# A change to a kernel

A Trainium2 kernel in Tile for eight cores. Each change is traced through the code before it is run; then its result is given, and at the end why.

## The inputs

From the reference program:

~~~python
D_MODEL = 2048
BATCH = 1
SEQ = 256
DEPTH = 2
N_EVEN = (DEPTH + 1) // 2
N_ODD = DEPTH // 2
D_FF = 256 * ((8 * D_MODEL + 3 * 256 - 1) // (3 * 256))
A_WIDTH = D_MODEL
A_CHUNK = 128
A_GROUP = 128
A_HEADS = A_WIDTH // A_GROUP
B_HEAD_DIM = 64
B_WIDTH = D_MODEL
B_HEADS = B_WIDTH // B_HEAD_DIM
B_GROUPS = 4
B_HPG = B_HEADS // B_GROUPS
B_STATE = 128
B_CONV = 4
B_CHUNK = 128
B_CONV_CH = B_WIDTH + 2 * B_GROUPS * B_STATE
AB_IN = 2 * A_WIDTH + B_WIDTH + B_CONV_CH + B_HEADS
AB_MIX = A_WIDTH + B_WIDTH
ATT_HEAD_DIM = 128
N_ATT_HEADS = D_MODEL // ATT_HEAD_DIM
D_HEADS = N_ATT_HEADS // 4
C_HEADS = N_ATT_HEADS - D_HEADS
C_WIDTH = C_HEADS * ATT_HEAD_DIM
D_WIDTH = D_HEADS * ATT_HEAD_DIM
CD_IN = 3 * (C_WIDTH + D_WIDTH)
CD_MIX = C_WIDTH + D_WIDTH
C_QBLOCK = 128
MOBA_BLOCK = 256
MOBA_TOPK = 3
MOBA_QSUB = 32
kernel_name = "hybrid_gmlp_ssd_stickbreak_moba_block"
~~~

The reference program's inputs, by name, type and shape, before any split over the cores:

~~~text
x: bfloat16 [1, 256, 2048]
c: bfloat16 [1, 2048]
norm_mix_g: bfloat16 [2, 2048]
norm_ffn_g: bfloat16 [2, 2048]
ada_w: bfloat16 [2, 2048, 12288]
ada_b: bfloat16 [2, 12288]
ffn_w_gate: bfloat16 [2, 2048, 5632]
ffn_w_up: bfloat16 [2, 2048, 5632]
ffn_w_down: bfloat16 [2, 5632, 2048]
ab_w_in: bfloat16 [1, 2048, 9248]
ab_w_out: bfloat16 [1, 4096, 2048]
gm_ln_g: bfloat16 [1, 2048]
gm_ln_b: bfloat16 [1, 2048]
gm_w_s: bfloat16 [1, 16, 128, 128]
gm_b_s: bfloat16 [1, 16, 128]
ssd_conv_w: bfloat16 [1, 4, 3072]
ssd_conv_b: bfloat16 [1, 3072]
ssd_dt_bias: bfloat16 [1, 32]
ssd_a_log: bfloat16 [1, 32]
ssd_d: bfloat16 [1, 32]
ssd_norm_g: bfloat16 [1, 2048]
cd_w_in: bfloat16 [1, 2048, 6144]
cd_w_out: bfloat16 [1, 2048, 2048]
moba_q_norm_g: bfloat16 [1, 128]
moba_k_norm_g: bfloat16 [1, 128]
~~~

## The kernel

This version passes the check below. Parts that the changes do not touch are left out, as marked.

~~~python
import numpy as np
import concourse.bass as bass
from concourse import mybir
BF = mybir.dt.bfloat16
F32 = mybir.dt.float32
ALU = mybir.AluOpType
AF = mybir.ActivationFunctionType
AX = mybir.AxisListType
G8 = [list(range(8))]
AXES = ("core_a", "core_b", "hbm")
D = 2048
EPS = 1e-6
NEG_BIG = -1e30
NAD = 4
SCALE = 128 ** -0.5
def input_shard_spec():
    return {
        "ffn_w_gate": (None, None, AXES),
        "ffn_w_up": (None, None, AXES),
        "ffn_w_down": (None, AXES, None),
        "cd_w_out": (None, AXES, None),
        "gm_w_s": (None, AXES, None, None),
# ... lines 23 to 33 left out
def kernel(tc, ins, outs):
# ... lines 35 to 37 left out
    es = ExitStack()
    with es:
# ... lines 40 to 44 left out
        def C(name, shape, dt=F32):
            return cst.tile(shape, dt, name=name)
        ALIAS = {"M": "w_t", "xtok": "wtt", "xc": "qk", "yo": "qksq", "lm": "sg",
                 "nsq": "sq", "vsq": "sq", "ysq": "sq", "yat": "ya", "xb": "yb", "fin": "vn"}
        ONE = {"sg", "e_t", "spt", "cbm", "w_t", "wtt", "qksq", "xw"}
        def W(name, shape, dt=F32):
            tag = ALIAS.get(name, name)
            return wk.tile(shape, dt, name=name, tag=tag, bufs=1 if tag in ONE else 2)
        def MM(name):
            return pmm.tile([128, 512], F32, name=name, tag="mm")
        def SM(name, shape=(128, 512), dt=F32):
            return psm.tile(list(shape), dt, name=name, tag="sm")
        pid = sp.partition_id()
        sp256 = sp.snap(pid * 256)
        sp128g = sp.snap((pid // 2) * 128)
        isd = pid // 6
        cdq = sp.snap(pid * 256 + isd * 3072)
        cdk = sp.snap(pid * 256 + isd * 2048)
        cdv = sp.snap(pid * 256 + isd * 1024)
        sp4 = sp.snap(pid * 4)
        last = []
        small = []
        def wdma(out, in_):
            i = sp.dma_start(out=out, in_=in_)
            if len(last) >= 3:
                tc.add_manual_dep(i.ins, last[-3].ins.name,
                                  mybir.DependencyInfo(mybir.DependencyClass.Sync, mybir.DependencyReason.DATA),
                                  reason="pace")
            last.append(i)
            for _ in range(2):
                if small:
                    small.pop(0)()
            return i
        def wa(name):
            return wp.tile([128, 2048], BF, name=name, tag="wa", bufs=14)
        def wd(name):
            return wp.tile([128, 2048], BF, name=name, tag="wd", bufs=NAD)
        def kview(w2d):
            return w2d.rearrange("(k p) n -> p k n", p=128)
# ... lines 84 to 91 left out
        def later(out, in_):
            small.append(lambda: sp.dma_start(out=out, in_=in_))
        V2 = C("V2", [12, 256], BF)
# ... lines 95 to 103 left out
        h4 = C("h4", [128, 12], BF)
# ... lines 105 to 119 left out
        SEL = C("SEL", [128, 8])
# ... lines 121 to 123 left out
        id_f = C("id_f", [128, 128])
# ... lines 125 to 129 left out
        tri2 = C("tri2", [128, 128])
        pool_e.affine_select(out=tri2[:], in_=ones_f[:], pattern=[[-1, 128]], compare_op=ALU.is_ge,
                             fill=0.0, base=0, channel_multiplier=1)
        id_b = C("id_b", [128, 128], BF)
# ... lines 134 to 140 left out
        L = {}
        def kview(w2d):
            return w2d.rearrange("(k p) n -> p k n", p=128)
        def load256(src, off, name, alloc):
            t = []
            for q in range(2):
                w = alloc(name)
                wdma(w[:].rearrange("p (k n) -> p k n", k=8), src[:, 8 * q:8 * q + 8, bass.ds(off, 256)])
                t.append(w)
            return t
        def ada_load(l, c):
            L["ada", l, c] = load256(kview(ins["ada_w"][l]), sp256 + c * 2048, "ada", wd)
        def gu_load(l):
            t = []
            gv = kview(ins["ffn_w_gate"][l])
            uv = kview(ins["ffn_w_up"][l])
            for q in range(8):
                w = wp.tile([128, 2, 1408], BF, name="wg", tag="wg", bufs=8)
                wdma(w[:, :, 0:704], gv[:, 2 * q:2 * q + 2, :])
                wdma(w[:, :, 704:1408], uv[:, 2 * q:2 * q + 2, :])
                t.append(w)
            L["gu", l] = t
        def down_load(l):
            t = []
            for i in range(6):
                w = wa("wdn")
                if i == 0:
                    wdma(w[64:128, :], ins["ffn_w_down"][l][0:64, :])
                else:
                    wdma(w[:], ins["ffn_w_down"][l][128 * i - 64:128 * i + 64, :])
                t.append(w)
            L["down", l] = t
        ada_load(0, 1)
        ada_load(0, 0)
        abw = kview(ins["ab_w_in"][0])
        L["v"] = load256(abw, sp256 + 2048, "abw", wa)
        L["xs"] = load256(abw, sp256 + 6144, "abw", wa)
        t = []
        for q in range(2):
            w = wa("abw")
            v = w[:].rearrange("p (k s n) -> p k s n", k=8, s=2)
            for s_ in range(2):
                wdma(v[:, :, s_, :], abw[:, 8 * q:8 * q + 8, bass.ds(sp128g + 8192 + 512 * s_, 128)])
            t.append(w)
        L["bc"] = t
        wdt = C("wdt", [128, 16, 4], BF)
        wdma(wdt[:], abw[:, :, bass.ds(sp4 + 9216, 4)])
        L["u"] = load256(abw, sp256, "abw", wa)
        L["z"] = load256(abw, sp256 + 4096, "abw", wa)
        L["about"] = []
        for kt in range(4):
            w = wa("abo")
            off = (2048 if kt >= 2 else 0) + 128 * (kt % 2)
            wdma(w[:], ins["ab_w_out"][0][bass.ds(sp256 + off, 128), :])
            L["about"].append(w)
        while small:
            small.pop(0)()
        for c in (2, 4, 3):
            ada_load(0, c)
        gu_load(0)
        down_load(0)
        ada_load(0, 5)
        for c in (1, 0, 2, 4, 3, 5):
            ada_load(1, c)
        cdw = kview(ins["cd_w_in"][0])
        L["k"] = load256(cdw, cdk + 1536, "cdw", wa)
        L["q"] = load256(cdw, cdq, "cdw", wa)
        L["vv"] = load256(cdw, cdv + 3072, "cdw", wa)
        L["cdout"] = []
        for i in range(2):
            w = wa("cdo")
            wdma(w[:], ins["cd_w_out"][0][128 * i:128 * i + 128, :])
            L["cdout"].append(w)
        gu_load(1)
        down_load(1)
        ugf, ug, rd, lnx, ybx = [], [], [], [], []
        for h in range(2):
            ugf.append(C(f"ug{h}", [128, 8, 130]))
            ug.append(ugf[h][:].bitcast(BF))
            rd.append(C(f"rd{h}", [128, 8, 256], BF))
            lnx.append(C(f"lnx{h}", [128, 8, 2]))
            ybx.append(C(f"ybx{h}", [128, 8, 1]))
        cc = es.enter_context(tc.collective(replica_groups=G8, sems=22,
                                            shared_outs=[t_[:] for t_ in ugf + rd + lnx + ybx]))
        es.enter_context(tc.manual_schedule(engines={mybir.EngineType.PE, mybir.EngineType.Pool}))
        sem_i = [0]
        def send(dst, src, **kw):
            s_ = cc.sems[sem_i[0]]
            sem_i[0] += 1
            inc = cc.remote_dma_broadcast_einops(dst, src, remote_sem=s_, **kw)
            cc.wait_inc(s_, inc, acquire=[dst])
        def weave(dense, *sides):
            sides = list(sides)
            for _ in dense:
                for g in list(sides):
                    if next(g, "end") == "end":
                        sides.remove(g)
        def drain(*gens):
            gens = list(gens)
            while gens:
                for g in list(gens):
                    if next(g, "end") == "end":
                        gens.remove(g)
        def seq(*gens):
            for g in gens:
                yield from g
        pc = SM("pc", [128, 512], BF)
        pe.transpose(pc[:, 0:16], cT[:], id_b[0:16, 0:16])
        cact = C("cact", [128, 16], BF)
        act.activation(out=cact[:], in_=pc[:, 0:16], func=AF.Silu)
        vec1 = C("vec1", [128, 2, 16])
        pv = SM("pv", [128, 512], BF)
        for j in range(2):
            pe.transpose(pv[:, 16 * j:16 * j + 16], V1[:, 128 * j:128 * j + 128], id_b[0:16, 0:16])
        dve.tensor_copy(out=vec1[:], in_=pv[:, 0:32].rearrange("p (j n) -> p j n", j=2))
        xo = C("xo", [128, 2, 256])
        for h in range(2):
            px = SM("px", [128, 512], BF)
            for j in range(2):
                pe.transpose(px[:, 128 * j:128 * j + 128], xt[:, h, 128 * j:128 * j + 128], id_b[:])
# ... lines 261 to 264 left out
        gate1 = C("gate1", [128, 2, 2, 2])
        def ada_mm(l, c):
            t = L["ada", l, c]
            ps = SM("pada")
            for j in range(2):
                for k in range(16):
                    pe.matmul(ps[:, j:j + 1], t[k // 8][:, (k % 8) * 256 + 128 * j:(k % 8) * 256 + 128 * j + 128],
                              cact[:, k:k + 1], start=(k == 0), stop=(k == 15))
                yield
            dve.tensor_tensor(out=mods[:, l, c, :].unsqueeze(2), in0=ps[:, 0:2].unsqueeze(2),
                              in1=vec1[:, :, 6 * l + c:6 * l + c + 1], op=ALU.add)
            w = 1 if c >= 3 else 0
            if c % 3 == 1:
                row = 12 + 2 * w + l
                dve.scalar_tensor_tensor(out=gsc[:, l, w, :].unsqueeze(2), in0=mods[:, l, c, :].unsqueeze(2), scalar=1.0,
                                         in1=vec1[:, :, row:row + 1], op0=ALU.add, op1=ALU.mult)
            elif c % 3 == 2:
                dve.tensor_scalar(out=gate1[:, l, w, :], in0=mods[:, l, c, :], scalar1=1.0, scalar2=None, op0=ALU.add)
        def norm_send(l, w, h):
            ts = slice(128 * h, 128 * h + 128)
            payf = W("pay", [128, 130])
            pay = payf[:].bitcast(BF)
            sq = W("nsq", [128, 2, 128], BF)
            dve.tensor_scalar(out=pay[:, 0:128], in0=xo[:, 0, ts], scalar1=gsc[:, l, w, 0:1], scalar2=None, op0=ALU.mult)
            act.activation(out=sq[:], in_=xo[:, :, ts], func=AF.Square)
            act.mul(out=pay[:, 129:257], in_=xo[:, 1, ts], mul=gsc[:, l, w, 1:2])
            for j in range(2):
                dve.tensor_copy(out=pay[:, 129 * j + 128:129 * j + 129], in_=mods[:, l, 3 * w, j:j + 1])
            yield
            ps = SM("pns")
            for j in range(2):
                pe.matmul(ps[:, 0:1], sq[:, j, :], onec[:, 0:1], start=(j == 0), stop=(j == 1))
            dve.tensor_copy(out=payf[:, 129:130], in_=ps[:, 0:1])
            send(ugf[h][:], payf[:], repeat="R p f -> S p R f")
        drain(ada_mm(0, 1))
        drain(ada_mm(0, 0))
        for h in range(2):
            drain(norm_send(0, 0, h))
        vec2 = C("vec2", [128, 2, 12])
        pv2 = SM("pv2", [128, 512], BF)
        for j in range(2):
            pe.transpose(pv2[:, 16 * j:16 * j + 12], V2[:, 128 * j:128 * j + 128], id_b[0:12, 0:12])
        dve.tensor_copy(out=vec2[:], in_=pv2[:, 0:32].rearrange("p (j n) -> p j n", j=2)[:, :, 0:12])
        cdiag = C("cdiag", [128, 4, 4, 128], BF)
        for t in range(4):
            for k in range(4):
                col = vec2[:, t, 1 + k:2 + k] if t < 2 else vec2[:, t - 2, 6 + k:7 + k]
                dve.tensor_scalar(out=cdiag[:, t, k, :], in0=id_b[:], scalar1=col, scalar2=None, op0=ALU.mult)
        def convb(t):
            return vec2[:, t, 5:6] if t < 2 else vec2[:, t - 2, 10:11]
        h4f = C("h4f", [128, 12])
        dve.tensor_copy(out=h4f[:], in_=h4[:])
        an = C("an", [128, 4])
        act.activation(out=an[:], in_=h4f[:, 4:8], func=AF.Exp)
        dve.tensor_scalar(out=an[:], in0=an[:], scalar1=-1.0, scalar2=None, op0=ALU.mult)
        dskip = C("dskip", [128, 4, 128], BF)
        for hd in range(4):
            dve.tensor_scalar(out=dskip[:, hd, :], in0=id_b[:], scalar1=h4f[:, 8 + hd:9 + hd], scalar2=None, op0=ALU.mult)
        wT = C("wT", [128, 2, 128], BF)
        def spatial():
            pw = SM("pw", [128, 512], BF)
            for j in range(2):
                pe.transpose(pw[:, 128 * j:128 * j + 128], gws[:, j, :], id_b[:])
            for j in range(2):
                dve.tensor_tensor(out=wT[:, j, :], in0=pw[:, 128 * j:128 * j + 128], in1=tri_f[:], op=ALU.mult)
            yield
        NEGF = C("NEGF", [128, 256])
        dve.memset(NEGF[:, 0:128], 0.0)
        dve.scalar_tensor_tensor(out=NEGF[:, 128:256], in0=id_f[:], scalar=SEL[:, 1:2], in1=tri2[:],
                                 op0=ALU.mult, op1=ALU.subtract)
        dve.tensor_scalar(out=NEGF[:, 128:256], in0=NEGF[:, 128:256], scalar1=1.0, scalar2=NEG_BIG,
                          op0=ALU.add, op1=ALU.mult)
        gqk = C("gqk", [128, 1])
        dve.tensor_tensor(out=gqk[:], in0=vec2[:, 0, 11:12], in1=vec2[:, 1, 11:12], op=ALU.mult)
        dve.tensor_scalar(out=gqk[:], in0=gqk[:], scalar1=SEL[:, 0:1], scalar2=SEL[:, 1:2], op0=ALU.mult, op1=ALU.add)
        def rsq_col(src_ap, n, scale, eps, name):
            t = W(name + "t", [128, n])
            dve.tensor_scalar(out=t[:], in0=src_ap, scalar1=scale, scalar2=eps, op0=ALU.mult, op1=ALU.add)
            r = W(name + "r", [128, n])
            pool_e.tensor_tensor(out=r[:], in0=t[:], in1=mhalf[:, 0:n], op=ALU.pow)
            return r
        def bc_diag(col):
            dg = W("dg", [128, 128])
            dve.tensor_scalar(out=dg[:], in0=id_f[:], scalar1=col, scalar2=None, op0=ALU.mult)
            return dg
        def bc_mm(dg):
            ps = SM("pbc")
            pe.matmul(ps[:, 0:128], ones_f[:], dg[:], start=True, stop=True)
            return ps
        def rs_begin(h):
            ss = W("nss", [128, 1])
            dve.tensor_reduce(out=ss[:], in_=ugf[h][:, :, 129:130].rearrange("p r o -> p (r o)"), axis=AX.X, op=ALU.add)
            r = rsq_col(ss[:], 1, 1.0 / D, EPS, "nr")
            return r, bc_diag(r[:])
        def rs_end(dg):
            ps = bc_mm(dg)
            bc = W("nbc", [128, 128])
            act.copy(out=bc[:], in_=ps[:, 0:128])
            return bc
        def mv(h, k, n=129):
            return ug[h][:, k // 2, 129 * (k % 2):129 * (k % 2) + n]
        def scaled(ps, n, bc):
            pv_ = ps[:, 0:129 * n].rearrange("p (n f) -> p n f", n=n)
            t = W("ev", [128, 3, 128])
            dve.tensor_tensor(out=t[:, 0:n, :], in0=pv_[:, :, 0:128], in1=bc[:].unsqueeze(1).broadcast_to([128, n, 128]),
                              op=ALU.mult)
            sh = W("evs", [128, 3])
            act.copy(out=sh[:, 0:n].unsqueeze(2), in_=pv_[:, :, 128:129])
            return t, sh
        def fin2(ps, bc, out, func=AF.Identity):
            t, sh = scaled(ps, 2, bc)
            for j in range(2):
                act.activation(out=out[:, j, :], in_=t[:, j, :], func=func, bias=sh[:, j:j + 1])
        def proj2(h, wt, name, out):
            ps = MM(name)
            for j in range(2):
                for k in range(16):
                    c0 = (k % 8) * 256 + 128 * j
                    pe.matmul(ps[:, 129 * j:129 * j + 129], wt[k // 8][:, c0:c0 + 128], mv(h, k),
                              start=(k == 0), stop=(k == 15))
                yield
            out.append(ps)
        def out_proj(h, kts, split):
            src = W("a2as", [128, 16, 128], BF)
            banks = [MM("po") for _ in range(4)]
            def mm(g, m, i):
                wt, mvv = kts[i]
                p0 = 64 if mvv.shape[0] == 64 else 0
                c0 = (4 * g + m) * 128
                pe.matmul(banks[g][:, 128 * m:128 * m + 128], wt[p0:128, c0:c0 + 128], mvv,
                          start=(i == 0 and (m == 0 or split == 0)), stop=(i == len(kts) - 1 and (m == 3 or split == 0)))
            for g in range(4):
                for m in range(4):
                    for i in range(split):
                        mm(g, m, i)
                if split:
                    yield
            for g in range(4):
                for m in range(4):
                    for i in range(split, len(kts)):
                        mm(g, m, i)
                o = src[:, 4 * g:4 * g + 4, :].rearrange("p a t -> p (a t)")
                if g % 2 == 0:
                    act.copy(out=o, in_=banks[g][:])
                else:
                    dve.tensor_copy(out=o, in_=banks[g][:])
                yield
            send(rd[h][:].rearrange("p r (j t) -> p r j t", j=2), src[:].rearrange("p (s j) t -> p s j t", j=2),
                 rearrange="R p S j t -> S p R j t")
        def resid(l, w, h):
# ... lines 415 to 421 left out
            yield
        def chain(l, w, h, delay):
            for _ in range(delay):
                yield
            yield from resid(l, w, h)
            yield from norm_send(l + w, 1 - w, h)
        S = [dict(), dict()]
        xraw = C("xraw", [128, 4, 259], BF)
        dve.memset(xraw[:, :, 0:3], 0.0)
        dtb2 = C("dtb2", [128, 4])
        def need(d, *keys):
            while not all(k in d for k in keys):
                yield
        def ab_v(h):
            s = S[h]
            s["r"], dg = rs_begin(h)
            o = []
            yield from proj2(h, L["v"], "pv1", o)
            s["bc"] = rs_end(dg)
            vT = W("vT", [128, 2, 128], BF)
            fin2(o[0], s["bc"], vT, AF.Gelu_apprx_tanh)
            vsq = W("vsq", [128, 2, 128], BF)
            act.activation(out=vsq[:], in_=vT[:], func=AF.Square)
            s["vT"], s["vsq"] = vT, vsq
        def ab_xs(h):
            o = []
            yield from proj2(h, L["xs"], "pxs", o)
            fin2(o[0], S[h]["bc"], xraw[:, 0:2, 3 + 128 * h:131 + 128 * h])
        def ab_bc(h):
            o = []
            yield from proj2(h, L["bc"], "pbc", o)
            fin2(o[0], S[h]["bc"], xraw[:, 2:4, 3 + 128 * h:131 + 128 * h])
        def ab_dt(h):
            s = S[h]
            pd = SM("pdt")
            if h == 0:
                for k in range(16):
                    pe.matmul(pd[:, 4:8], mv(0, k)[:, 128:129].broadcast_to([128, 128]), wdt[:, k, :],
                              start=(k == 0), stop=(k == 15))
                dve.tensor_tensor(out=dtb2[:], in0=pd[:, 4:8], in1=h4f[:, 0:4], op=ALU.add)
            for k in range(16):
                pe.matmul(pd[:, 0:4], mv(h, k, 128), wdt[:, k, :], start=(k == 0), stop=(k == 15))
            dtr = W("dtr", [128, 4])
            dve.scalar_tensor_tensor(out=dtr[:], in0=pd[:, 0:4], scalar=s["r"][:], in1=dtb2[:], op0=ALU.mult, op1=ALU.add)
            s["dtr"] = dtr
            yield
        def ab_u(h):
            o = []
            yield from proj2(h, L["u"], "pu", o)
            gu = W("guT", [128, 2, 128], BF)
            fin2(o[0], S[h]["bc"], gu, AF.Gelu_apprx_tanh)
            S[h]["gu"] = gu
        def ab_z(h):
            o = []
            yield from proj2(h, L["z"], "pz", o)
            sz = W("szT", [128, 2, 128], BF)
            fin2(o[0], S[h]["bc"], sz, AF.Silu)
            S[h]["sz"] = sz
        Ssb = C("Ssb", [128, 256], BF)
        def ssd(h):
            s = S[h]
            yield from need(s, "dtr")
            xc = W("xc", [128, 4, 128], BF)
            pcv = SM("pcv")
            for t in range(4):
                for k in range(4):
                    pe.matmul(pcv[:, 128 * t:128 * t + 128], cdiag[:, t, k, :], xraw[:, t, 128 * h + k:128 * h + k + 128],
                              start=(k == 0), stop=(k == 3))
            for t in range(4):
                act.activation(out=xc[:, t, :], in_=pcv[:, 128 * t:128 * t + 128], func=AF.Silu, bias=convb(t))
            BT, CT = xc[:, 2, :], xc[:, 3, :]
            dtr = s["dtr"]
            ab_ = W("dab", [128, 4])
            dve.scalar_tensor_tensor(out=ab_[:], in0=dtr[:], scalar=-1.0, in1=dtr[:], op0=ALU.mult, op1=ALU.min)
            act.activation(out=ab_[:], in_=ab_[:], func=AF.Exp)
            act.activation(out=ab_[:], in_=ab_[:], func=AF.Ln, bias=1.0)
            dt = W("dt", [128, 4])
            dve.scalar_tensor_tensor(out=dt[:], in0=dtr[:], scalar=0.0, in1=ab_[:], op0=ALU.max, op1=ALU.add)
            adt = W("adt", [128, 4])
            dve.tensor_tensor(out=adt[:], in0=dt[:], in1=an[:], op=ALU.mult)
            yield
            yield
            pa = SM("pa")
            pe.matmul(pa[:, 0:4], tri_f[:], adt[:], start=True, stop=True)
            acum = W("acum", [128, 4])
            dve.tensor_copy(out=acum[:], in_=pa[:, 0:4])
            pab = SM("pab")
            for hd in range(4):
                pe.matmul(pab[:, 128 * hd:128 * hd + 128], adt[:, hd:hd + 1].broadcast_to([128, 128]), tri_f[:],
                          start=True, stop=True)
            sg = W("sg", [128, 4, 128])
# ... lines 513 to 535 left out
            M = W("M", [128, 4, 128], BF)
# ... lines 537 to 539 left out
            if h == 0:
                xw = W("xw", [128, 4, 64], BF)
                dve.tensor_tensor(out=xw[:], in0=xtok[:, 0:256].rearrange("p (h c) -> p h c", h=4),
                                  in1=wst[:].unsqueeze(2).broadcast_to([128, 4, 64]), op=ALU.mult)
            yield
            yield
            py = SM("py")
            if h == 1:
                pyo = SM("pyo")
                pe.matmul(pyo[:, 0:256], CT, Ssb[:], start=True, stop=True)
                yo = W("yo", [128, 4, 64])
                dve.tensor_tensor(out=yo[:], in0=pyo[:, 0:256].rearrange("p (h c) -> p h c", h=4),
                                  in1=eac[:].unsqueeze(2).broadcast_to([128, 4, 64]), op=ALU.mult)
            for hd in range(4):
                cs = slice(64 * hd, 64 * hd + 64)
                pe.matmul(py[:, cs], M[:, hd, :], xtok[:, cs], start=True, stop=False)
                pe.matmul(py[:, cs], dskip[:, hd, :], xtok[:, cs], start=False, stop=True)
            ytok = W("ytok", [128, 256], BF)
            if h == 0:
                dve.tensor_copy(out=ytok[:], in_=py[:, 0:256])
                pst = SM("pst")
                pe.matmul(pst[:, 0:256], xtok[:, 256:384], xw[:].rearrange("p h c -> p (h c)"), start=True, stop=True)
                act.copy(out=Ssb[:], in_=pst[:, 0:256])
            else:
                dve.tensor_tensor(out=ytok[:], in0=py[:, 0:256], in1=yo[:].rearrange("p h c -> p (h c)"), op=ALU.add)
            yield
            yield from need(s, "sz")
            pyt = SM("pyt", [128, 512], BF)
            for j in range(2):
                pe.transpose(pyt[:, 128 * j:128 * j + 128], ytok[:, 128 * j:128 * j + 128], id_b[:])
            yz = W("yz", [128, 2, 128], BF)
            dve.tensor_tensor(out=yz[:], in0=pyt[:, 0:256].rearrange("p (j t) -> p j t", j=2), in1=s["sz"][:], op=ALU.mult)
            ysq = W("ysq", [128, 2, 128], BF)
            act.activation(out=ysq[:], in_=yz[:], func=AF.Square)
            yield
            pys = SM("pys")
            for j in range(2):
                pe.matmul(pys[:, 0:1], ysq[:, j, :], onec[:, 0:1], start=(j == 0), stop=(j == 1))
# ... lines 578 to 617 left out
            dve.tensor_tensor(out=ya[:], in0=pm[:, 0:256].rearrange("p (j t) -> p j t", j=2), in1=s["gu"][:], op=ALU.mult)
            s["ya"] = ya
        def yb_fin(h):
            s = S[h]
            yield from need(s, "yz")
            yield
            ss = W("yss", [128, 1])
            dve.tensor_reduce(out=ss[:], in_=ybx[h][:].rearrange("p r o -> p (r o)"), axis=AX.X, op=ALU.add)
            r = rsq_col(ss[:], 1, 1.0 / D, EPS, "yr")
            dg = bc_diag(r[:])
            yield
            ps = bc_mm(dg)
            yb = W("yb", [128, 2, 128], BF)
            for j in range(2):
                dve.scalar_tensor_tensor(out=yb[:, j, :], in0=s["yz"][:, j, :], scalar=vec2[:, j, 0:1], in1=ps[:, 0:128],
                                         op0=ALU.mult, op1=ALU.mult)
            s["yb"] = yb
        def ab_out(h):
            s = S[h]
            kts = [(L["about"][j], s["ya"][:, j, :]) for j in range(2)]
            kts += [(L["about"][2 + j], s["yb"][:, j, :]) for j in range(2)]
            yield from out_proj(h, kts, 2)
        acts = [None, None]
        def ffn_up(l, h):
            r, dg = rs_begin(h)
            bc = None
            sg = W("sgt", [128, 6, 128], BF)
            a = W("act", [128, 6, 128], BF)
            for tiles in ((0, 1, 2), (5, 6, 7), (3, 4), (8, 9, 10)):
                n = len(tiles)
                ps = MM("pgu")
                for i in range(n):
                    c0 = tiles[i] * 128
                    for k in range(16):
                        pe.matmul(ps[:, 129 * i:129 * i + 129], L["gu", l][k // 2][:, k % 2, c0:c0 + 128], mv(h, k),
                                  start=(k == 0), stop=(k == 15))
                    if i < n - 1:
                        yield
                if bc is None:
                    bc = rs_end(dg)
                t, sh = scaled(ps, n, bc)
                for i, c in enumerate(tiles):
                    if c <= 5:
                        act.activation(out=sg[64:128, c, :], in_=t[0:64, i, :], func=AF.Silu, bias=sh[0:64, i:i + 1])
                    if c <= 4:
                        act.activation(out=sg[0:64, c + 1, :], in_=t[64:128, i, :], func=AF.Silu, bias=sh[64:128, i:i + 1])
                    if c >= 5:
                        p0 = 64 if c == 5 else 0
                        dve.scalar_tensor_tensor(out=a[p0:128, c - 5, :], in0=t[p0:128, i, :], scalar=sh[p0:128, i:i + 1],
                                                 in1=sg[p0:128, c - 5, :], op0=ALU.add, op1=ALU.mult)
                yield
            acts[h] = a
        def ffn_down(l, h):
            kts = [(L["down", l][i], acts[h][64 if i == 0 else 0:128, i, :]) for i in range(6)]
            yield from out_proj(h, kts, 3)
        kall = C("kall", [128, 2, 256], BF)
        vtok = [C(f"vtok{h}", [128, 2, 128], BF) for h in range(2)]
        A = [dict(), dict()]
        def cd_proj(h):
            s = A[h]
            ts = slice(128 * h, 128 * h + 128)
            r, dg = rs_begin(h)
            o = []
            yield from proj2(h, L["k"], "pk", o)
            bc = rs_end(dg)
            qk = W("qk", [128, 4, 128], BF)
            fin2(o[0], bc, qk[:, 2:4, :])
            yield from proj2(h, L["q"], "pq", o)
            fin2(o[1], bc, qk[:, 0:2, :])
            sq = W("qksq", [128, 4, 128], BF)
            act.activation(out=sq[:], in_=qk[:], func=AF.Square)
            s["sq"], s["qk"] = sq, qk
            yield from proj2(h, L["vv"], "pvv", o)
            vr = W("vraw", [128, 2, 128], BF)
            fin2(o[2], bc, vr)
            s["vr"] = vr
        def attn(h):
# ... lines 695 to 715 left out
            K = 128 * (h + 1)
# ... lines 717 to 736 left out
            P = e
# ... lines 738 to 777 left out
        def cd_out(h):
            yield from out_proj(h, [(L["cdout"][i], A[h]["y"][:, i, :]) for i in range(2)], 0)
        def final(h, delay):
            for _ in range(delay):
                yield
            yield from resid(1, 1, h)
            xb = W("xb", [128, 2, 128], BF)
            dve.tensor_copy(out=xb[:], in_=xo[:, :, 128 * h:128 * h + 128])
            yield
            pf = SM("pfin", [128, 512], BF)
            for j in range(2):
                pe.transpose(pf[:, 128 * j:128 * j + 128], xb[:, j, :], id_b[:])
            fin = W("fin", [128, 128])
            act.copy(out=fin[:].bitcast(BF), in_=pf[:, 0:256])
            send(ugf[h][:, :, 0:128], fin[:], repeat="R p f -> S p R f")
            sp.dma_start(out=outs[0][0][128 * h:128 * h + 128, :].rearrange("p (r f) -> p r f", r=8),
                         in_=ug[h][:, :, 0:256])
        s0, s1, g0, g1 = ssd(0), ssd(1), gmlp(0), gmlp(1)
        y0, y1 = yb_fin(0), yb_fin(1)
        weave(seq(ab_v(0), ab_v(1), ab_xs(0), ab_bc(0), ab_dt(0), ab_xs(1), ab_bc(1), ab_dt(1), spatial(), ab_u(0), ab_z(0),
                  ab_u(1), ab_z(1)), g0, g1, s0, s1, y0, y1)
        drain(s0, g0, y0)
        weave(ab_out(0), s1, g1, y1)
        drain(ada_mm(0, 2), s1, g1, y1)
        drain(ab_out(1))
        drain(ada_mm(0, 4))
        drain(ada_mm(0, 3))
        drain(chain(0, 0, 0, 0))
        def ffn_stage(l, fill, n0, n1):
            weave(ffn_up(l, 0), chain(l, 0, 1, 1))
            weave(ffn_down(l, 0))
            weave(ffn_up(l, 1), n0, fill)
            drain(n0)
            weave(ffn_down(l, 1), fill)
            drain(fill)
        fill = seq(ada_mm(0, 5), *[ada_mm(1, c) for c in (1, 0, 2, 4, 3, 5)])
        ffn_stage(0, fill, chain(0, 1, 0, 6), None)
        a0, a1 = attn(0), attn(1)
        c1 = chain(0, 1, 1, 0)
        weave(cd_proj(0), a0)
        drain(c1)
        weave(cd_proj(1), a0, a1)
        drain(a0)
        weave(cd_out(0), a1)
        drain(a1)
        drain(cd_out(1))
        drain(chain(1, 0, 0, 0))
        ffn_stage(1, iter(()), final(0, 7), None)
        drain(final(1, 0))
~~~

## The check

Each version is built for the chip and then run in the instruction-level simulator with its race detector on. The run must end, and the outputs must be finite and agree with the reference within bounds. A version can fail by a data race, a semaphore race, a deadlock, NaN or inf, wrong values, a read of memory that it has not written, or a refusal by the build. The simulator fills memory that was never written with NaN and refuses most reads of bytes that still belong to an earlier tile. Tile gives a tile its slot at its first write; tiles of one tag take their slots in the order in which the code first writes them, while other ready work may be reordered; a deadlock over slots is found when the kernel is built. The race detector takes semaphore waits and drains, with what follows from them, as order. Queue order serves between TensorE's matmuls and transposes, except in the row-tile case below; on another engine it does not order a compute instruction's write after an earlier compute instruction's read, whatever the distance. It also counts as data races, when nothing orders them, two engines on one PSUM bank and 32-partition quadrant, reads included; two matmuls from different row tiles of one tiling mode into one bank and quadrant; and two Pool instructions in which different Q7 cores both read or both write the same 16 partitions, the cores being counted from each operand's start partition. A wait on an engine's compute instruction covers its earlier compute instructions. Most reads of SBUF or PSUM bytes last written under another tensor's name are refused, padding included.

## Change 1, to the kernel above

~~~diff
--- before.py
+++ after.py
@@ -64,14 +64,18 @@
         sp4 = sp.snap(pid * 4)
         last = []
         small = []
-        def wdma(out, in_):
+        def wdma(out, in_, cost=0.8):
             i = sp.dma_start(out=out, in_=in_)
-            if len(last) >= 3:
-                tc.add_manual_dep(i.ins, last[-3].ins.name,
-                                  mybir.DependencyInfo(mybir.DependencyClass.Sync, mybir.DependencyReason.DATA),
-                                  reason="pace")
-            last.append(i)
-            for _ in range(2):
+            tot = 0.0
+            for j in range(len(last) - 1, -1, -1):
+                tot += last[j][1]
+                if tot >= 2.9:
+                    tc.add_manual_dep(i.ins, last[j][0].ins.name,
+                                      mybir.DependencyInfo(mybir.DependencyClass.Sync, mybir.DependencyReason.DATA),
+                                      reason="pace")
+                    break
+            last.append((i, cost))
+            for _ in range(1):
                 if small:
                     small.pop(0)()
             return i
@@ -145,7 +149,9 @@
             t = []
             for q in range(2):
                 w = alloc(name)
-                wdma(w[:].rearrange("p (k n) -> p k n", k=8), src[:, 8 * q:8 * q + 8, bass.ds(off, 256)])
+                v = w[:].rearrange("p (k n) -> p k n", k=8)
+                for e in range(2):
+                    wdma(v[:, 4 * e:4 * e + 4, :], src[:, 8 * q + 4 * e:8 * q + 4 * e + 4, bass.ds(off, 256)])
                 t.append(w)
             return t
         def ada_load(l, c):
@@ -156,8 +162,8 @@
             uv = kview(ins["ffn_w_up"][l])
             for q in range(8):
                 w = wp.tile([128, 2, 1408], BF, name="wg", tag="wg", bufs=8)
-                wdma(w[:, :, 0:704], gv[:, 2 * q:2 * q + 2, :])
-                wdma(w[:, :, 704:1408], uv[:, 2 * q:2 * q + 2, :])
+                wdma(w[:, :, 0:704], gv[:, 2 * q:2 * q + 2, :], 1.1)
+                wdma(w[:, :, 704:1408], uv[:, 2 * q:2 * q + 2, :], 1.1)
                 t.append(w)
             L["gu", l] = t
         def down_load(l):
@@ -167,7 +173,7 @@
                 if i == 0:
                     wdma(w[64:128, :], ins["ffn_w_down"][l][0:64, :])
                 else:
-                    wdma(w[:], ins["ffn_w_down"][l][128 * i - 64:128 * i + 64, :])
+                    wdma(w[:], ins["ffn_w_down"][l][128 * i - 64:128 * i + 64, :], 1.6)
                 t.append(w)
             L["down", l] = t
         ada_load(0, 1)
@@ -180,7 +186,7 @@
             w = wa("abw")
             v = w[:].rearrange("p (k s n) -> p k s n", k=8, s=2)
             for s_ in range(2):
-                wdma(v[:, :, s_, :], abw[:, 8 * q:8 * q + 8, bass.ds(sp128g + 8192 + 512 * s_, 128)])
+                wdma(v[:, :, s_, :], abw[:, 8 * q:8 * q + 8, bass.ds(sp128g + 8192 + 512 * s_, 128)], 1.5)
             t.append(w)
         L["bc"] = t
         wdt = C("wdt", [128, 16, 4], BF)
@@ -191,7 +197,7 @@
         for kt in range(4):
             w = wa("abo")
             off = (2048 if kt >= 2 else 0) + 128 * (kt % 2)
-            wdma(w[:], ins["ab_w_out"][0][bass.ds(sp256 + off, 128), :])
+            wdma(w[:], ins["ab_w_out"][0][bass.ds(sp256 + off, 128), :], 1.6)
             L["about"].append(w)
         while small:
             small.pop(0)()
@@ -200,7 +206,7 @@
         gu_load(0)
         down_load(0)
         ada_load(0, 5)
-        for c in (1, 0, 2, 4, 3, 5):
+        for c in (1, 0):
             ada_load(1, c)
         cdw = kview(ins["cd_w_in"][0])
         L["k"] = load256(cdw, cdk + 1536, "cdw", wa)
@@ -209,10 +215,13 @@
         L["cdout"] = []
         for i in range(2):
             w = wa("cdo")
-            wdma(w[:], ins["cd_w_out"][0][128 * i:128 * i + 128, :])
+            wdma(w[:], ins["cd_w_out"][0][128 * i:128 * i + 128, :], 1.6)
             L["cdout"].append(w)
+        for c in (2, 4, 3):
+            ada_load(1, c)
         gu_load(1)
         down_load(1)
+        ada_load(1, 5)
         ugf, ug, rd, lnx, ybx = [], [], [], [], []
         for h in range(2):
             ugf.append(C(f"ug{h}", [128, 8, 130]))
@@ -222,7 +231,8 @@
             ybx.append(C(f"ybx{h}", [128, 8, 1]))
         cc = es.enter_context(tc.collective(replica_groups=G8, sems=22,
                                             shared_outs=[t_[:] for t_ in ugf + rd + lnx + ybx]))
-        es.enter_context(tc.manual_schedule(engines={mybir.EngineType.PE, mybir.EngineType.Pool}))
+        es.enter_context(tc.manual_schedule(engines={mybir.EngineType.PE, mybir.EngineType.Pool, mybir.EngineType.DVE,
+                                                   mybir.EngineType.Activation}))
         sem_i = [0]
         def send(dst, src, **kw):
             s_ = cc.sems[sem_i[0]]
@@ -247,7 +257,12 @@
         pc = SM("pc", [128, 512], BF)
         pe.transpose(pc[:, 0:16], cT[:], id_b[0:16, 0:16])
         cact = C("cact", [128, 16], BF)
-        act.activation(out=cact[:], in_=pc[:, 0:16], func=AF.Silu)
+        cth = C("cth", [128, 16])
+        chf = C("chf", [128, 16])
+        act.preload_act_table_set("gelu_apprx_tanh_and_others")
+        act.activation(out=cth[:], in_=pc[:, 0:16], func=AF.Tanh, scale=0.5)
+        dve.tensor_scalar(out=chf[:], in0=pc[:, 0:16], scalar1=0.5, scalar2=None, op0=ALU.mult)
+        dve.scalar_tensor_tensor(out=cact[:], in0=cth[:], scalar=1.0, in1=chf[:], op0=ALU.add, op1=ALU.mult)
         vec1 = C("vec1", [128, 2, 16])
         pv = SM("pv", [128, 512], BF)
         for j in range(2):
@@ -301,27 +316,30 @@
         for h in range(2):
             drain(norm_send(0, 0, h))
         vec2 = C("vec2", [128, 2, 12])
-        pv2 = SM("pv2", [128, 512], BF)
-        for j in range(2):
-            pe.transpose(pv2[:, 16 * j:16 * j + 12], V2[:, 128 * j:128 * j + 128], id_b[0:12, 0:12])
-        dve.tensor_copy(out=vec2[:], in_=pv2[:, 0:32].rearrange("p (j n) -> p j n", j=2)[:, :, 0:12])
         cdiag = C("cdiag", [128, 4, 4, 128], BF)
-        for t in range(4):
-            for k in range(4):
-                col = vec2[:, t, 1 + k:2 + k] if t < 2 else vec2[:, t - 2, 6 + k:7 + k]
-                dve.tensor_scalar(out=cdiag[:, t, k, :], in0=id_b[:], scalar1=col, scalar2=None, op0=ALU.mult)
+        h4f = C("h4f", [128, 12])
+        an = C("an", [128, 4])
+        dskip = C("dskip", [128, 4, 128], BF)
+        wT = C("wT", [128, 2, 128], BF)
+        cbh = C("cbh", [128, 4])
         def convb(t):
             return vec2[:, t, 5:6] if t < 2 else vec2[:, t - 2, 10:11]
-        h4f = C("h4f", [128, 12])
-        dve.tensor_copy(out=h4f[:], in_=h4[:])
-        an = C("an", [128, 4])
-        act.activation(out=an[:], in_=h4f[:, 4:8], func=AF.Exp)
-        dve.tensor_scalar(out=an[:], in0=an[:], scalar1=-1.0, scalar2=None, op0=ALU.mult)
-        dskip = C("dskip", [128, 4, 128], BF)
-        for hd in range(4):
-            dve.tensor_scalar(out=dskip[:, hd, :], in0=id_b[:], scalar1=h4f[:, 8 + hd:9 + hd], scalar2=None, op0=ALU.mult)
-        wT = C("wT", [128, 2, 128], BF)
-        def spatial():
+        def mixer_consts():
+            pv2 = SM("pv2", [128, 512], BF)
+            for j in range(2):
+                pe.transpose(pv2[:, 16 * j:16 * j + 12], V2[:, 128 * j:128 * j + 128], id_b[0:12, 0:12])
+            dve.tensor_copy(out=vec2[:], in_=pv2[:, 0:32].rearrange("p (j n) -> p j n", j=2)[:, :, 0:12])
+            for t in range(4):
+                for k in range(4):
+                    col = vec2[:, t, 1 + k:2 + k] if t < 2 else vec2[:, t - 2, 6 + k:7 + k]
+                    dve.tensor_scalar(out=cdiag[:, t, k, :], in0=id_b[:], scalar1=col, scalar2=None, op0=ALU.mult)
+                dve.tensor_scalar(out=cbh[:, t:t + 1], in0=convb(t), scalar1=0.5, scalar2=None, op0=ALU.mult)
+            dve.tensor_copy(out=h4f[:], in_=h4[:])
+            yield
+        def mixer_consts2():
+            for hd in range(4):
+                dve.tensor_scalar(out=dskip[:, hd, :], in0=id_b[:], scalar1=h4f[:, 8 + hd:9 + hd], scalar2=None,
+                                  op0=ALU.mult)
             pw = SM("pw", [128, 512], BF)
             for j in range(2):
                 pe.transpose(pw[:, 128 * j:128 * j + 128], gws[:, j, :], id_b[:])
@@ -329,14 +347,15 @@
                 dve.tensor_tensor(out=wT[:, j, :], in0=pw[:, 128 * j:128 * j + 128], in1=tri_f[:], op=ALU.mult)
             yield
         NEGF = C("NEGF", [128, 256])
-        dve.memset(NEGF[:, 0:128], 0.0)
-        dve.scalar_tensor_tensor(out=NEGF[:, 128:256], in0=id_f[:], scalar=SEL[:, 1:2], in1=tri2[:],
-                                 op0=ALU.mult, op1=ALU.subtract)
-        dve.tensor_scalar(out=NEGF[:, 128:256], in0=NEGF[:, 128:256], scalar1=1.0, scalar2=NEG_BIG,
-                          op0=ALU.add, op1=ALU.mult)
         gqk = C("gqk", [128, 1])
-        dve.tensor_tensor(out=gqk[:], in0=vec2[:, 0, 11:12], in1=vec2[:, 1, 11:12], op=ALU.mult)
-        dve.tensor_scalar(out=gqk[:], in0=gqk[:], scalar1=SEL[:, 0:1], scalar2=SEL[:, 1:2], op0=ALU.mult, op1=ALU.add)
+        def attn_consts():
+            dve.memset(NEGF[:, 0:128], 0.0)
+            dve.scalar_tensor_tensor(out=NEGF[:, 128:256], in0=id_f[:], scalar=SEL[:, 1:2], in1=tri2[:],
+                                     op0=ALU.mult, op1=ALU.subtract)
+            dve.tensor_scalar(out=NEGF[:, 128:256], in0=NEGF[:, 128:256], scalar1=1.0, scalar2=NEG_BIG,
+                              op0=ALU.add, op1=ALU.mult)
+            dve.tensor_tensor(out=gqk[:], in0=vec2[:, 0, 11:12], in1=vec2[:, 1, 11:12], op=ALU.mult)
+            dve.tensor_scalar(out=gqk[:], in0=gqk[:], scalar1=SEL[:, 0:1], scalar2=SEL[:, 1:2], op0=ALU.mult, op1=ALU.add)
         def rsq_col(src_ap, n, scale, eps, name):
             t = W(name + "t", [128, n])
             dve.tensor_scalar(out=t[:], in0=src_ap, scalar1=scale, scalar2=eps, op0=ALU.mult, op1=ALU.add)
@@ -466,16 +485,27 @@
             s["dtr"] = dtr
             yield
         def ab_u(h):
-            o = []
-            yield from proj2(h, L["u"], "pu", o)
+            S[h]["pu"] = []
+            yield from proj2(h, L["u"], "pu", S[h]["pu"])
+        def ab_u_act(h):
             gu = W("guT", [128, 2, 128], BF)
-            fin2(o[0], S[h]["bc"], gu, AF.Gelu_apprx_tanh)
+            fin2(S[h]["pu"][0], S[h]["bc"], gu, AF.Gelu_apprx_tanh)
             S[h]["gu"] = gu
+            return
+            yield
         def ab_z(h):
             o = []
             yield from proj2(h, L["z"], "pz", o)
             sz = W("szT", [128, 2, 128], BF)
-            fin2(o[0], S[h]["bc"], sz, AF.Silu)
+            zt = W("zt", [128, 2, 128])
+            t, sh = scaled(o[0], 2, S[h]["bc"])
+            shh = W("shh", [128, 2])
+            dve.tensor_scalar(out=shh[:], in0=sh[:, 0:2], scalar1=0.5, scalar2=None, op0=ALU.mult)
+            for j in range(2):
+                act.activation(out=zt[:, j, :], in_=t[:, j, :], func=AF.Tanh, bias=shh[:, j:j + 1], scale=0.5)
+            dve.tensor_tensor(out=t[:, 0:2, :], in0=t[:, 0:2, :], in1=sh[:, 0:2].unsqueeze(2).broadcast_to([128, 2, 128]),
+                              op=ALU.add)
+            dve.scalar_tensor_tensor(out=sz[:], in0=zt[:], scalar=1.0, in1=t[:, 0:2, :], op0=ALU.add, op1=ALU.mult)
             S[h]["sz"] = sz
         Ssb = C("Ssb", [128, 256], BF)
         def ssd(h):
@@ -487,8 +517,23 @@
                 for k in range(4):
                     pe.matmul(pcv[:, 128 * t:128 * t + 128], cdiag[:, t, k, :], xraw[:, t, 128 * h + k:128 * h + k + 128],
                               start=(k == 0), stop=(k == 3))
+            cvt = W("cvt", [128, 4, 128])
+            cvh = W("cvh", [128, 4, 128])
             for t in range(4):
-                act.activation(out=xc[:, t, :], in_=pcv[:, 128 * t:128 * t + 128], func=AF.Silu, bias=convb(t))
+                cs = slice(128 * t, 128 * t + 128)
+                act.activation(out=cvt[:, t, :], in_=pcv[:, cs], func=AF.Tanh, bias=cbh[:, t:t + 1], scale=0.5)
+                dve.tensor_scalar(out=cvh[:, t, :], in0=pcv[:, cs], scalar1=0.5, scalar2=cbh[:, t:t + 1],
+                                  op0=ALU.mult, op1=ALU.add)
+            for t in range(2):
+                ts2 = slice(2 * t, 2 * t + 2)
+                dve.scalar_tensor_tensor(out=xc[:, ts2, :], in0=cvt[:, ts2, :], scalar=1.0, in1=cvh[:, ts2, :],
+                                         op0=ALU.add, op1=ALU.mult)
+            s["xc"] = xc
+            yield from need(S[1], "xc")
+            if h == 0:
+                act.preload_act_table_set("natural_log_exp_and_others")
+                act.activation(out=an[:], in_=h4f[:, 4:8], func=AF.Exp)
+                dve.tensor_scalar(out=an[:], in0=an[:], scalar1=-1.0, scalar2=None, op0=ALU.mult)
             BT, CT = xc[:, 2, :], xc[:, 3, :]
             dtr = s["dtr"]
             ab_ = W("dab", [128, 4])
@@ -499,7 +544,6 @@
             dve.scalar_tensor_tensor(out=dt[:], in0=dtr[:], scalar=0.0, in1=ab_[:], op0=ALU.max, op1=ALU.add)
             adt = W("adt", [128, 4])
             dve.tensor_tensor(out=adt[:], in0=dt[:], in1=an[:], op=ALU.mult)
-            yield
             yield
             pa = SM("pa")
             pe.matmul(pa[:, 0:4], tri_f[:], adt[:], start=True, stop=True)
@@ -568,7 +612,8 @@
             for j in range(2):
                 pe.transpose(pyt[:, 128 * j:128 * j + 128], ytok[:, 128 * j:128 * j + 128], id_b[:])
             yz = W("yz", [128, 2, 128], BF)
-            dve.tensor_tensor(out=yz[:], in0=pyt[:, 0:256].rearrange("p (j t) -> p j t", j=2), in1=s["sz"][:], op=ALU.mult)
+            dve.scalar_tensor_tensor(out=yz[:], in0=pyt[:, 0:256].rearrange("p (j t) -> p j t", j=2), scalar=0.5,
+                                     in1=s["sz"][:], op0=ALU.mult, op1=ALU.mult)
             ysq = W("ysq", [128, 2, 128], BF)
             act.activation(out=ysq[:], in_=yz[:], func=AF.Square)
             yield
@@ -638,35 +683,52 @@
             kts += [(L["about"][2 + j], s["yb"][:, j, :]) for j in range(2)]
             yield from out_proj(h, kts, 2)
         acts = [None, None]
-        def ffn_up(l, h):
+        GROUPS = ((0, 1, 2), (5, 6, 7), (3, 4), (8, 9, 10))
+        def up_evac(h, tiles, ps, bc, sg, a):
+            n = len(tiles)
+            t, sh = scaled(ps, n, bc)
+            for i, c in enumerate(tiles):
+                if c <= 5:
+                    act.activation(out=sg[64:128, c, :], in_=t[0:64, i, :], func=AF.Silu, bias=sh[0:64, i:i + 1])
+                if c <= 4:
+                    act.activation(out=sg[0:64, c + 1, :], in_=t[64:128, i, :], func=AF.Silu, bias=sh[64:128, i:i + 1])
+                if c >= 5:
+                    p0 = 64 if c == 5 else 0
+                    dve.scalar_tensor_tensor(out=a[p0:128, c - 5, :], in0=t[p0:128, i, :], scalar=sh[p0:128, i:i + 1],
+                                             in1=sg[p0:128, c - 5, :], op0=ALU.add, op1=ALU.mult)
+        def ffn_up(l, h, kouter):
             r, dg = rs_begin(h)
             bc = None
             sg = W("sgt", [128, 6, 128], BF)
             a = W("act", [128, 6, 128], BF)
-            for tiles in ((0, 1, 2), (5, 6, 7), (3, 4), (8, 9, 10)):
-                n = len(tiles)
-                ps = MM("pgu")
-                for i in range(n):
-                    c0 = tiles[i] * 128
-                    for k in range(16):
-                        pe.matmul(ps[:, 129 * i:129 * i + 129], L["gu", l][k // 2][:, k % 2, c0:c0 + 128], mv(h, k),
-                                  start=(k == 0), stop=(k == 15))
-                    if i < n - 1:
+            acts[h] = a
+            def mm(ps, i, c, k, start, stop):
+                pe.matmul(ps[:, 129 * i:129 * i + 129], L["gu", l][k // 2][:, k % 2, 128 * c:128 * c + 128], mv(h, k),
+                          start=start, stop=stop)
+            if kouter:
+                banks = [MM("pgu") for _ in range(4)]
+                for k in range(16):
+                    for ps, tiles in zip(banks, GROUPS):
+                        for i, c in enumerate(tiles):
+                            mm(ps, i, c, k, k == 0 and i == 0, k == 15 and i == len(tiles) - 1)
+                    if k == 3:
+                        bc = rs_end(dg)
+                    if k % 2 == 1:
                         yield
-                if bc is None:
-                    bc = rs_end(dg)
-                t, sh = scaled(ps, n, bc)
-                for i, c in enumerate(tiles):
-                    if c <= 5:
-                        act.activation(out=sg[64:128, c, :], in_=t[0:64, i, :], func=AF.Silu, bias=sh[0:64, i:i + 1])
-                    if c <= 4:
-                        act.activation(out=sg[0:64, c + 1, :], in_=t[64:128, i, :], func=AF.Silu, bias=sh[64:128, i:i + 1])
-                    if c >= 5:
-                        p0 = 64 if c == 5 else 0
-                        dve.scalar_tensor_tensor(out=a[p0:128, c - 5, :], in0=t[p0:128, i, :], scalar=sh[p0:128, i:i + 1],
-                                                 in1=sg[p0:128, c - 5, :], op0=ALU.add, op1=ALU.mult)
-                yield
-            acts[h] = a
+                for ps, tiles in zip(banks, GROUPS):
+                    up_evac(h, tiles, ps, bc, sg, a)
+            else:
+                for tiles in GROUPS:
+                    ps = MM("pgu")
+                    for i, c in enumerate(tiles):
+                        for k in range(16):
+                            mm(ps, i, c, k, k == 0, k == 15)
+                        if i < len(tiles) - 1:
+                            yield
+                    if bc is None:
+                        bc = rs_end(dg)
+                    up_evac(h, tiles, ps, bc, sg, a)
+                    yield
         def ffn_down(l, h):
             kts = [(L["down", l][i], acts[h][64 if i == 0 else 0:128, i, :]) for i in range(6)]
             yield from out_proj(h, kts, 3)
@@ -792,35 +854,53 @@
             send(ugf[h][:, :, 0:128], fin[:], repeat="R p f -> S p R f")
             sp.dma_start(out=outs[0][0][128 * h:128 * h + 128, :].rearrange("p (r f) -> p r f", r=8),
                          in_=ug[h][:, :, 0:256])
+        def take(gen, n):
+            for _ in range(n):
+                if next(gen, "end") == "end":
+                    return
+                yield
         s0, s1, g0, g1 = ssd(0), ssd(1), gmlp(0), gmlp(1)
         y0, y1 = yb_fin(0), yb_fin(1)
-        weave(seq(ab_v(0), ab_v(1), ab_xs(0), ab_bc(0), ab_dt(0), ab_xs(1), ab_bc(1), ab_dt(1), spatial(), ab_u(0), ab_z(0),
-                  ab_u(1), ab_z(1)), g0, g1, s0, s1, y0, y1)
+        weave(seq(ab_v(0), mixer_consts(), ab_v(1), ab_xs(0), ab_bc(0), ab_dt(0), ab_xs(1), ab_bc(1), ab_dt(1),
+                  mixer_consts2(), ab_u(0), ab_u(1), ab_u_act(0), ab_u_act(1), ab_z(0), ab_z(1)), g0, g1, s0, s1, y0, y1)
+        weave(ada_mm(0, 2), s0, g0, y0, s1, g1, y1)
         drain(s0, g0, y0)
         weave(ab_out(0), s1, g1, y1)
-        drain(ada_mm(0, 2), s1, g1, y1)
-        drain(ab_out(1))
-        drain(ada_mm(0, 4))
-        drain(ada_mm(0, 3))
-        drain(chain(0, 0, 0, 0))
-        def ffn_stage(l, fill, n0, n1):
-            weave(ffn_up(l, 0), chain(l, 0, 1, 1))
-            weave(ffn_down(l, 0))
-            weave(ffn_up(l, 1), n0, fill)
-            drain(n0)
-            weave(ffn_down(l, 1), fill)
-            drain(fill)
-        fill = seq(ada_mm(0, 5), *[ada_mm(1, c) for c in (1, 0, 2, 4, 3, 5)])
-        ffn_stage(0, fill, chain(0, 1, 0, 6), None)
+        weave(ada_mm(0, 4), s1, g1, y1)
+        weave(ada_mm(0, 3), s1, g1, y1)
+        drain(s1, g1, y1)
+        weave(ab_out(1), chain(0, 0, 0, 2))
+        act.preload_act_table_set("silu_and_others")
+        weave(ffn_up(0, 0, True), chain(0, 0, 1, 1))
+        u1 = ffn_up(0, 1, False)
+        weave(take(u1, 6))
+        drain(ffn_down(0, 0))
+        c0, c1 = chain(0, 1, 0, 3), chain(0, 1, 1, 0)
+        f = seq(ada_mm(0, 5), ada_mm(1, 1), ada_mm(1, 0))
+        weave(u1, f)
+        weave(ffn_down(0, 1), f, c0)
+        drain(f, c0)
+        attn_consts()
+        act.preload_act_table_set("natural_log_exp_and_others")
         a0, a1 = attn(0), attn(1)
-        c1 = chain(0, 1, 1, 0)
         weave(cd_proj(0), a0)
         drain(c1)
         weave(cd_proj(1), a0, a1)
         drain(a0)
         weave(cd_out(0), a1)
+        f = seq(ada_mm(1, 2), ada_mm(1, 4), ada_mm(1, 3))
+        c0 = chain(1, 0, 0, 6)
+        weave(f, a1)
         drain(a1)
         drain(cd_out(1))
-        drain(chain(1, 0, 0, 0))
-        ffn_stage(1, iter(()), final(0, 7), None)
+        drain(c0)
+        act.preload_act_table_set("silu_and_others")
+        weave(ffn_up(1, 0, True), chain(1, 0, 1, 1))
+        u1 = ffn_up(1, 1, False)
+        weave(take(u1, 6))
+        drain(ffn_down(1, 0))
+        f0 = final(0, 4)
+        weave(u1, ada_mm(1, 5))
+        weave(ffn_down(1, 1), f0)
+        drain(f0)
         drain(final(1, 0))
~~~

### Trace

1. Hunks in order.
 - `wdma`: cost-based pacing, and one `small` pop per call instead of two.
 - `load256`: each wa/wd tile now arrives by two DMAs.
 - gu, down, bc, about and cdout loads get costs. `ada_load(1, 2/4/3)` moves behind cdout, and `ada_load(1, 5)` goes last (tags wd, wa, wg).
 - `manual_schedule` gains DVE and Activation.
 - `cact` through Tanh; new tiles `cth`, `chf`.
 - Constants move into `mixer_consts`, `mixer_consts2` and `attn_consts`. `an` is declared at the top, and its write moves into `ssd`. New `cbh`.
 - `ab_u` is split, and `ab_z` uses Tanh (new tags zt, shh).
 - `ssd`: cvt/cvh, key `"xc"`, `need(S[1], "xc")`, `an` written under `if h == 0`, one yield removed. yz gains a factor 0.5.
 - `ffn_up`: `up_evac`, and a k-outer form over four mm banks.
 - `take` and a new driver order.

2. Pacing. With cost 0.8 the backward sum reaches 2.9 at the fourth previous DMA (3.2), so the dependency always points at an earlier load. `last[j][0].ins.name` matches the tuple appended. Small DMAs left over after the about loads are emitted by `while small:`, before any consumer is traced. Nothing breaks here.

3. `load256` bytes: q=1, e=1 gives source rows 12:16 and tile columns 4:8 of k. The four pieces cover all 16 k with no overlap.

4. Could the load order deadlock on slots? wd has 4 slots, so two ada pairs. Load order is (0,1),(0,0),(0,2),(0,4),(0,3),(0,5),(1,1),(1,0),(1,2),(1,4),(1,3),(1,5), and the driver's `ada_mm` order is the same. The load of (1,3) needs (1,2) consumed, which happens after `cd_out(0)`; k, q, vv and cdout precede it in the load list. wa: v2+xs2+bc2+u2+z2+about4 = 14. down0 follows v, xs and bc; the cd loads follow u, z and about; down1 follows down0. `ada_load(1, 5)` waits on (1,4), consumed before `ffn_up(1, 0)`. No cycle.

5. Arithmetic of the Tanh forms. silu(x) = 0.5x(1+tanh(x/2)). `cact` is (tanh+1)·0.5x. `cvh` is 0.5·pcv + cbh with `cbh` half the bias, and cvt uses the same argument. sz lacks 0.5, and yz applies `scalar=0.5`. All agree. The bf16 read of `pc` from PSUM is legal, since VectorE reads any dtype there.

6. k-outer banks. For k=0, i=0 `start` is set, which clears the written bits of the whole bank; i=1 and i=2 find clear bits and overwrite. For k=1 to 15 all accumulate. The Trainium skill's page on PSUM describes exactly this as legal: one first_mm per bank, disjoint columns (0:129, 129:258, 258:387). `out_proj` also takes four mm tiles. The evacuation order of GROUPS is unchanged, so sg columns are written before a reads them.

7. `take(u1, 6)`: groups (0,1,2) and (5,6,7) yield three times each, so u1 stops after two evacuations, holding no bank. The remainder yields five times. f, advanced five times there, has finished (0,5) and (1,1); it ends at its seventh step, in the second trip of `weave(ffn_down(0, 1), f, c0)`, while c0 is still in its delay of 3. So gsc and mods for layer 1 are written before `norm_send(1, 0, 0)`.

8. k-outer `ffn_up` gives 8 yields to `chain(0, 0, 1, 1)` where there were 11, and the chain is not drained. `resid` is partly left out, so its yield count cannot be fixed here.

9. Now `an`. The old code wrote it at top level before any `ssd` ran. Now the only printed writes are in
 `if h == 0:` … `act.activation(out=an[:], in_=h4f[:, 4:8], func=AF.Exp)` and the negation after it, placed after `yield from need(S[1], "xc")`. The read, in both halves, is `dve.tensor_tensor(out=adt[:], in0=dt[:], in1=an[:], op=ALU.mult)`. Does s0 always trace the write before s1 traces the read?

10. Running the weave by hand; sides are g0, g1, s0, s1, y0, y1.
 - Trip of `ab_dt(0)`: `S[0]["dtr"]` is set. s0 passes `need(s, "dtr")`, builds xc(0), and meets `need(S[1], "xc")`; the key is absent, so it yields. s1 yields, lacking `S[1]["dtr"]`.
 - Trips of `ab_xs(1)` and `ab_bc(1)`: s0 and s1 keep yielding.
 - Trip of `ab_dt(1)`: `s["dtr"] = dtr` is executed, then the dense generator yields. s0 is advanced first: `"xc"` is still not in S[1], so it yields again. s1 is next: dtr is present, it emits pcv, cvt, cvh and xc(1), and sets `s["xc"] = xc`.

11. What does s1 do next in that same step? Its own `yield from need(S[1], "xc")` looks at S[1], which is its own dictionary; `while not all(...)` is false at once, so nothing is yielded. `if h == 0:` is skipped. Then come `ab_`, Exp, Ln, dt and adt, with no yield among the printed lines up to the one after adt. So s1 emits the product with `an` in this trip.

12. s0 resumes only in the following trip and there emits the Exp into `an`. In trace order the read for h=1 therefore stands before the first write. Can another line fill `an`? Neither `C("an", [128, 4])` nor `mixer_consts` writes it, and the left-out part of `ssd` lies after this point. Can scheduling swap them? Dependencies follow trace order, so the later write is a write after a read, and DVE is now in manual order besides.

13. Effect: `adt` of half 1 uses bytes of `an` that nothing has written, NaN in the simulator. It would flow through `pa` and the exponentials into y of tokens 128 to 255. The first event is the read itself.

14. Other order questions. `chain(0, 0, 0, 2)` beside `ab_out(1)` reads rd[0] after `ab_out(0)`; peers' rd[0] data follow from all their reads of ug[0], so reuse of ugf[0] is ordered. The count of sends stays at 22 in the printed changes. Pu tiles hold two mm banks until `ab_u_act`, then free them in order.

15. Weighing: the read of `an` by s1 before its only writer is fixed by the generator order, on every schedule. The uncertain resid yield count comes later. The forecast is a read of never-written memory; NaN reported as such, or a builder complaint about a tile without a slot, are the less likely forms.

Verdict before the run: it reads memory that it has not written, or goes out of bounds (chance of passing: 4 in 100).

### Result

The version read memory that it had not written, or went out of bounds.

~~~text
concourse.bass_interp.WorkerFailure: Worker process crashed during simulation: 1 (exit code 1), 2 (exit code 1), 3 (exit code 1), 4 (exit code 1), 5 (exit code 1), 6 (exit code 1), 7 (exit code 1), 8 (exit code 1)
Worker 1 raised RuntimeError: Attempt to read data for sbuf tensor an_501 (id: 121) accessed memory that's uninitialized
(The other workers' errors are in this exception's `raised`, and on stderr.)
~~~

## Trying a fix

Steps 10 to 12 found it: `an_501` is `an`, read uninitialized by s1's `adt` on workers 1 to 8. Writing `an` first in s1 would not suffice: s1 would still read `Ssb` ahead of s0's write. Waiting for s0's `Ssb` orders both, and `xtok` and `M` with them.

~~~diff
--- before.py
+++ after.py
@@ -531,4 +531,6 @@
             s["xc"] = xc
             yield from need(S[1], "xc")
+            if h == 1:
+                yield from need(S[0], "Ssb")
             if h == 0:
                 act.preload_act_table_set("natural_log_exp_and_others")
@@ -605,4 +607,5 @@
                 pe.matmul(pst[:, 0:256], xtok[:, 256:384], xw[:].rearrange("p h c -> p (h c)"), start=True, stop=True)
                 act.copy(out=Ssb[:], in_=pst[:, 0:256])
+                s["Ssb"] = Ssb
             else:
                 dve.tensor_tensor(out=ytok[:], in0=py[:, 0:256], in1=yo[:].rearrange("p h c -> p (h c)"), op=ALU.add)
~~~

s1 still publishes `xc` before waiting, so s0 gets past its own wait, writes `an`, and sets the new key only after `Ssb`. No circular wait arises. The one-slot tiles of s0 up to `py` are then used up before s1 writes its own. The later drain of s1 completes it before `ab_out(1)`. What remains is a fault in the new driver order or in the left-out `resid` and `attn`, hidden until now; a pass is somewhat more likely than not. Chance of passing: 66 in 100.

The patched version passed the check.

The patch adds one wait and the key that it tests. The pass confirms that this wait closes the fault; a wait for `an` alone was not tested, and nothing ran on a chip. The message prints only worker 1's error, so "on workers 1 to 8" is proven for the crashes, not the read. The `Ssb` and one-slot claims lean on left-out lines. s1 waits for more than `adt` needs: it emits nothing between `xc` and s0's write of `Ssb`. Two separate waits, for `an` before s1's `adt` and for `Ssb` before s1's `pyo`, are another form; it was not run, and whether the one-slot tiles allow it depends on left-out lines.

## Why change 1 failed

The deciding rule comes from the code: generator order is program order here, and a dependency follows the order in which the code emits a write and a read, so none can put a later write first. A key tested in S[1] holds back s0 but not s1, which sets it itself.

Before the change `an` was written at top level before any `ssd` ran. A chip would be harmed: half 1 would multiply by whatever those SBUF bytes held.

The trace in hindsight. The forecast was right, by the real cause. Steps 9 to 12 decided it, and step 12's remark that the late write cannot be swapped ahead agrees with the error.

Step 14's "the count of sends stays at 22" rests partly on left-out lines and was not counted. Step 8's doubt about the `resid` yields also rests on left-out lines; the failing run does not settle it, while the patched version passes with that driver order unchanged.

The trace stopped at `an` and did not follow `Ssb`, which s1, a trip ahead by the printed yields, would have read before s0's `act.copy(out=Ssb[:], in_=pst[:, 0:256])`. The patched version guards that with `need(S[0], "Ssb")`; no run showed that fault by itself.

To carry over. When a top-level constant's write moves into one of two interleaved generators, advance both by hand past the gating key and confirm that the writer's line is emitted before the other generator's read; do the same for state handed from the first to the second.
